# A change to a kernel

A Trainium2 kernel in Tile. Each change is traced through the code before it is run; then its result is given, and at the end why.

## The inputs

From the reference program:

~~~python
D_MODEL = 1024
BATCH = 1
SEQ = 1024
DEPTH = 1
SSM_GROUP = 16
SSM_GROUPS = D_MODEL // 32
SSM_WIDTH = SSM_GROUP * SSM_GROUPS
SSM_STATE = 64
DT_MIN = 1e-3
DT_MAX = 1e-1
FOX_HEAD_DIM = 64
FOX_HEADS = D_MODEL // 128
FOX_WIDTH = FOX_HEADS * FOX_HEAD_DIM
Q_BLOCK = 128
MEM_LEN = 256
MEM_HEADS = 4
MEM_HEAD_DIM = 128
MEM_WIDTH = MEM_HEADS * MEM_HEAD_DIM
FFN_HIDDEN = -(-8 * D_MODEL // (3 * 256)) * 256
N_BRANCHES = 2
RMS_EPS = 1e-6
SPLIT_Q = SSM_WIDTH
SPLIT_K = SPLIT_Q + FOX_WIDTH
SPLIT_V = SPLIT_K + FOX_WIDTH
SPLIT_F = SPLIT_V + FOX_WIDTH
SPLIT_G = SPLIT_F + FOX_HEADS
IN_WIDTH = SPLIT_G + N_BRANCHES * D_MODEL
kernel_name = "hybrid_s5_fox_gated_block"
~~~

The reference program's inputs, by name, type and shape:

~~~text
x: float32 [1, 1024, 1024]
mem: float32 [1, 256, 1024]
norm_mix: float32 [1, 1024]
w_in: float32 [1, 1024, 4104]
b_forget: float32 [1, 8]
lam_re: float32 [1, 32, 64]
lam_im: float32 [1, 32, 64]
log_dt: float32 [1, 32]
b_re: float32 [1, 32, 64, 16]
b_im: float32 [1, 32, 64, 16]
c_re: float32 [1, 32, 16, 64]
c_im: float32 [1, 32, 16, 64]
d_skip: float32 [1, 512]
w_glu: float32 [1, 512, 2048]
w_fox_o: float32 [1, 512, 1024]
w_mix_out: float32 [1, 1024, 1024]
norm_mem_q: float32 [1, 1024]
norm_mem_kv: float32 [1, 1024]
w_mem_q: float32 [1, 1024, 512]
w_mem_kv: float32 [1, 1024, 1024]
w_mem_o: float32 [1, 512, 1024]
norm_ffn: float32 [1, 1024]
w_ffn_in: float32 [1, 1024, 5632]
w_ffn_out: float32 [1, 2816, 1024]
norm_final: float32 [1024]
~~~

## The kernel

This version passes the check below. Parts that the changes do not touch are left out, as marked.

~~~python
from collections import namedtuple
from contextlib import ExitStack
import concourse.bass as bass
import concourse.tile as tile
from concourse import mybir
from concourse.masks import make_identity
from concourse._compat import with_exitstack
F32 = mybir.dt.float32
F32R = mybir.dt.float32r
I32 = mybir.dt.int32
BF16 = mybir.dt.bfloat16
AF = mybir.ActivationFunctionType
# ... lines 13 to 16 left out
P = 128
D = 1024
L = 1024
# ... lines 20 to 22 left out
DH = 64
ML = 256
MH = 4
FH = 2816
EPS = 1e-6
SLOT = 1040
WSLOT = 1088
# ... lines 30 to 38 stand in the diff
Fm Fn G D0 D1 D2 F0 F1 D3 F2 F3 X24 Qm Qn R-1 Tm0 Tm1 Tm2 Tm3 Em0 Em1 W0 Em2 Em3 X6 W1 K0 D4 W2 K1 Q0 M D5 W3 j0 Q1 R0 k0 F4 K2 Q2 j1 W4 k1 S0v K3 F5 Q3 R1 j2 S1v W5 k2 V0 D6 j3 S2v k3 V1 S3v F6 | F7 D7 L T00 E00 T01 E01 T02 E02 T03 E03 W6 Q4 Q5 R2
T04 E04 T05 E05 V2 D8 T06 E06 T07 E07 W7 V3 S4v S5v W8 v D9 U00 Q6 Q7 R3 S6v S7v W9 Da u00
T10 E10 T11 E11 U10 Wa T12 E12 T13 E13 Db u10 T14 E14 U20 Wb T15 E15 T16 E16 T17 E17 u20 U30 P0 u30 P1 U01 P2 u01 U11 u11 P3 U21 P4 u21 U31 P5 u31
"""
EXTRA = (5, 8, 8, 10, 11, 11, 14, 15, 15, 17, 18, 18, 21, 22, 22, 24, 24, 25, 25, 28, 29, 29, 31)
MAGIC = 12582912.0
RSQRT_BITS = 1597463007.0
# ... lines 46 to 52 left out
MULT = [*range(1, 9), *range(0, 128, 8), *range(0, 1024, 128)]
# ... lines 54 to 62 left out
class Act:
    def __init__(self, pool, tag, bufs, nk, n, kg=2, name="a", lazy=False):
        self.kg, self.width = kg, D // kg
        def mk(s, k, h):
            return pool.tile([P, D], F32R, tag=tag, bufs=bufs, name=f"{name}{s}{k}_{h}") \
                .rearrange("p (k c) -> p k c", k=kg)
        def half(h):
            for k in range(nk // kg):
                for s, t in (("h", self.hi), ("l", self.lo)):
                    t[k][h] = mk(s, k, h)
        n_h = n // self.width
        self.hi, self.lo = [[[None] * n_h for _ in range(nk // kg)] for _ in range(2)]
        self.half = half
# ... lines 76 to 87 left out
def weave(main, side, lead=0):
    n, m, done = len(main) - lead, len(side), 0
    for i, f in enumerate(main):
# ... lines 91 to 95 left out
class Shared:
    def __init__(self, pool):
        self.pool = pool
    def tmp(self, name, dt=F32):
        return self.pool.tile([P, D], dt, tag="tmp", bufs=6, name=name)
    def half(self, name, dt=F32):
        return self.pool.tile([P, 512], dt, tag="half", bufs=8, name=name)
class Block:
    BANKS = {"mm": 3, "sc": 2, "pv": 2, "misc": 1}
    def __init__(self, ctx, tc):
        self.tc, self.nc = tc, tc.nc
        nc = self.nc
        self.V, self.A, self.G, self.T, self.S = nc.vector, nc.scalar, nc.gpsimd, nc.tensor, nc.sync
        self.const = ctx.enter_context(tc.tile_pool(name="const", bufs=1))
        self.small = ctx.enter_context(tc.tile_pool(name="small", bufs=3))
        self.wpool = ctx.enter_context(tc.tile_pool(name="wpool", bufs=4))
        self.dram = ctx.enter_context(tc.tile_pool(name="dram", bufs=1, space=DRAM))
# ... lines 113 to 119 left out
    def bank(self, tag=None):
        if tag is None:
            self.nbank = (self.nbank + 1) % 5
            tag = ("mm", "sc", "mm", "sc", "mm")[self.nbank]
        return self.psum.tile([P, 512], F32, tag=tag, bufs=self.BANKS[tag], name=tag)
    def wload(self, src, pool_lo=False):
        cols = src.shape[-1]
        raw = self.wpool.tile([P, SLOT], F32, tag="raw", bufs=2, name="raw")
        self.S.dma_start(raw[:, :cols], src)
        hi = self.wpool.tile([P, WSLOT], F32R, tag="whi", name="whi")
        lo = self.wpool.tile([P, WSLOT], F32R, tag="wlo", name="wlo")
        self.split(hi[:, :cols], lo[:, :cols], raw[:, :cols], pool_lo)
        return hi, lo
    def wblock(self, src, nk, pool_lo=False):
        n = src.shape[-1]
        return tuple(t[:, :n].rearrange("p (k c) -> p k c", k=nk) for t in self.wload(src, pool_lo))
    def mm3(self, ps, lh, ll, rh, rl, first, last):
        T = self.T
        T.matmul(ps, lh, rh, start=first, stop=False)
        T.matmul(ps, lh, rl, start=False, stop=False)
        T.matmul(ps, ll, rh, start=False, stop=last)
    def gemm_t(self, ps, wh, wl, act, h, nk, k0=0):
        for k in range(nk):
            rh, rl = act.rhs(k, h)
            self.mm3(ps, wh[:, k0 + k, :], wl[:, k0 + k, :], rh, rl, k == 0, k == nk - 1)
    def split(self, hi, lo, src, pool_lo=False):
        self.A.copy(hi, src)
        (self.G if pool_lo else self.V).tensor_sub(lo, src, f32(hi))
    def rstd(self, src):
        ss = self.small.tile([P, 2], F32, name="ss")
        for i in range(2):
            self.A.activation(self.junk, src[:, 512 * i:512 * i + 512], AF.Square, scale=1.0 / 32, accum_out=ss[:, i:i + 1])
        return self.rsqrt(ss, parts=2)
    def rsqrt(self, ms, parts=1):
        G, n = self.G, ms.shape[-1] // parts
# ... lines 155 to 159 left out
        G.tensor_tensor(out=r, in0=v, in1=self.mhalf[:, 0:n], op=ALU.pow)
        G.tensor_tensor(out=t, in0=r, in1=r, op=ALU.mult)
        G.tensor_tensor(out=t, in0=t, in1=v, op=ALU.mult)
        G.tensor_scalar(out=t, in0=t, scalar1=-0.5, scalar2=1.5, op0=ALU.mult, op1=ALU.add)
        G.tensor_tensor(out=r, in0=t, in1=r, op=ALU.mult)
        return r
    def rsqrt_dve(self, a, b):
        V = self.V
        v, m, ri = [self.small.tile([P, 1], dt, name=s) for s, dt in (("fv", F32), ("fm", F32), ("fr", I32))]
        r = f32(ri)
        V.tensor_scalar(out=v, in0=a, scalar1=b, scalar2=None, op0=ALU.add)
        V.tensor_scalar(out=ri, in0=v.bitcast(I32), scalar1=-0.5, scalar2=RSQRT_BITS, op0=ALU.mult, op1=ALU.add)
        V.tensor_scalar(out=m, in0=v, scalar1=-0.5, scalar2=None, op0=ALU.mult)
        for _ in range(3):
# ... lines 174 to 176 left out
    def bcast_gain(self, pool, g):
        gb = pool.tile([P, D], F32, tag="gbc", bufs=1, name="gbc")
        self.S.dma_start(gb, g.partition_broadcast(P))
        return gb
    def norm_scale(self, xs, src, r, gb, pool=False):
# ... lines 182 to 187 left out
        ps = self.bank(bank)
# ... lines 189 to 199 left out
        ps = self.bank("misc")
        one = self.ident.bitcast(BF16)
        for _ in range(n):
            self.T.matmul(ps[:, :2 * P], one[:, :P], one, start=True, stop=True)
    def exp_parts(self, tile_, X):
        V = self.V
        xc, k, r, p = [tile_(s) for s in ("xc", "k", "r", "p")]
        V.tensor_scalar(out=xc, in0=X, scalar1=-87.0, scalar2=88.0, op0=ALU.max, op1=ALU.min)
        V.tensor_scalar(out=k, in0=xc, scalar1=INV_LN2, scalar2=MAGIC, op0=ALU.mult, op1=ALU.add)
        V.tensor_scalar(out=k, in0=k, scalar1=-MAGIC, scalar2=None, op0=ALU.add)
        V.scalar_tensor_tensor(out=r, in0=k, scalar=-LN2_HI, in1=xc, op0=ALU.mult, op1=ALU.add)
        V.scalar_tensor_tensor(out=r, in0=k, scalar=-LN2_LO, in1=r, op0=ALU.mult, op1=ALU.add)
        V.tensor_scalar(out=p, in0=r, scalar1=EXP_C[0], scalar2=None, op0=ALU.mult)
# ... lines 213 to 215 left out
        V.tensor_scalar(out=ib, in0=k, scalar1=127.0, scalar2=8388608.0, op0=ALU.add, op1=ALU.mult)
        return p, f32(ib)
    def sincos(self, pool, tmp_pool, X, n, tag):
        V = self.V
# ... lines 220 to 222 left out
        V.tensor_scalar(out=k, in0=X, scalar1=INV_2PI, scalar2=MAGIC, op0=ALU.mult, op1=ALU.add)
        V.tensor_scalar(out=k, in0=k, scalar1=-MAGIC, scalar2=None, op0=ALU.add)
        V.scalar_tensor_tensor(out=h, in0=k, scalar=-TWO_PI_1, in1=X, op0=ALU.mult, op1=ALU.add)
        V.scalar_tensor_tensor(out=h, in0=k, scalar=-TWO_PI_2, in1=h, op0=ALU.mult, op1=ALU.add)
        V.scalar_tensor_tensor(out=h, in0=k, scalar=-TWO_PI_3, in1=h, op0=ALU.mult, op1=ALU.add)
        V.tensor_scalar(out=h, in0=h, scalar1=0.5, scalar2=None, op0=ALU.mult)
        V.tensor_mul(h2, h, h)
        V.tensor_scalar(out=s, in0=h2, scalar1=SIN_C[0], scalar2=None, op0=ALU.mult)
        for a in SIN_C[1:]:
            V.scalar_tensor_tensor(out=s, in0=s, scalar=a, in1=h2, op0=ALU.add, op1=ALU.mult)
        V.scalar_tensor_tensor(out=s, in0=s, scalar=1.0, in1=h, op0=ALU.add, op1=ALU.mult)
        V.tensor_scalar(out=c, in0=h2, scalar1=COS_C[0], scalar2=None, op0=ALU.mult)
        for a in COS_C[1:]:
            V.scalar_tensor_tensor(out=c, in0=c, scalar=a, in1=h2, op0=ALU.add, op1=ALU.mult)
        sn, cs = tl("sn"), tl("cs")
        V.scalar_tensor_tensor(out=sn, in0=c, scalar=1.0, in1=s, op0=ALU.add, op1=ALU.mult)
        V.tensor_scalar(out=sn, in0=sn, scalar1=2.0, scalar2=None, op0=ALU.mult)
        V.tensor_mul(cs, s, s)
        V.tensor_scalar(out=cs, in0=cs, scalar1=-2.0, scalar2=1.0, op0=ALU.mult, op1=ALU.add)
        return sn, cs, s
@with_exitstack
def hybrid_block_kernel(ctx: ExitStack, tc: tile.TileContext, x, mem, norm_in, w_u, w_qk, w_v, w_gate, b_forget,
                        ssm_par, w_glu, w_fox_o, w_mix_out, norm_mem_q, w_mem_q, w_mem_kv, w_mem_o,
                        norm_ffn, w_ffn_in, w_ffn_out, norm_final, out):
    B = Block(ctx, tc)
    nc, V, A, G, T, S = B.nc, B.V, B.A, B.G, B.T, B.S
# ... lines 249 to 255 left out
    gate_d = B.dram.tile([2 * D, L], F32, name="gate_d")
# ... lines 257 to 262 left out
    big = ctx.enter_context(tc.tile_pool(name="big", bufs=16))
    uT = Act(big, "big", 16, 8, L, name="u")
    with tc.tile_pool(name="ssm", bufs=1) as sp:
        s5 = S5(B, sp, ssm_par)
        with tc.tile_pool(name="xin", bufs=1) as xp:
            stage_in(B, xp, s5, x, mem, norm_in, w_u, w_mem_kv, uT, u_d, kv_d)
        with tc.tile_pool(name="qp", bufs=1, reuse_waits="tile") as qp:
            stage_ssm(B, s5, qp, uT, w_gate, gate_d, u_d, y_d, yo_d, w_ffn_in, f_d)
    sh = Shared(ctx.enter_context(tc.tile_pool(name="sh", bufs=1, reuse_waits="tile")))
    glu = Glu(B, sh, big, yo_d, w_glu, gate_d)
    with tc.tile_pool(name="fox", bufs=1, reuse_waits="tile") as fp:
        Fox(B, fp, sh, uT, w_qk, w_v, b_forget[0], cum_d, rd_d, att_d).run(
            glu, mix_sums(B, sh, w_mix_out, ms_d))
    with tc.tile_pool(name="st2", bufs=1, reuse_waits="tile") as s2:
        stage_tail(B, big, s2, sh, xt, glu, att_d, gate_d, kv_d, w_fox_o, w_mix_out, ms_d, f_d, norm_mem_q, w_mem_q,
                   w_mem_o, norm_ffn[0], w_ffn_in, w_ffn_out, norm_final, out)
def stage_in(B, xp, s5, x, mem, norm_in, w_u, w_mem_kv, uT, u_d, kv_d):
    V, A, T, S, small = B.V, B.A, B.T, B.S, B.small
    junk = xp.tile([P, D], BF16, name="junk")
    mT = Act(xp, "mT", 4, 8, ML, kg=4, name="m")
    tiles, ss, rs, raw, w, ps, us, kv = {}, {}, {}, {}, {}, {}, [], []
    names = {"m": -2, "n": -1, **{str(t): t for t in range(NT)}}
    gain = xp.tile([P, 16], F32, name="gain")
    def fetch(t):
        tiles[t] = xp.tile([P, D], F32, tag="xt", bufs=8, name="xt")
        S.dma_start(tiles[t], mem[(t + 2) * P:(t + 3) * P, :] if t < 0 else x[t * P:(t + 1) * P, :])
# ... lines 289 to 299 left out
    def scale(t, on):
# ... lines 301 to 328 left out
    def wget(i):
        raw[i] = xp.tile([P, D], F32, tag="raw", bufs=2, name="rawx") if i % 4 > 1 else \
            B.wpool.tile([P, SLOT], F32, tag="raw", bufs=2, name="raw")[:, :D]
        S.dma_start(raw[i], w_mem_kv[i] if i < 8 else w_u[i - 8])
    def wsplit(i, pool):
        hl = [B.wpool.tile([P, WSLOT], F32R, tag=t_, name=t_)[:, :D] for t_ in ("whi", "wlo")]
# ... lines 335 to 348 left out
    def keys_out(h):
        if not kv:
            kv.extend(xp.tile([P, D], F32R, tag="kv", bufs=4, name="kv") for _ in range(4))
        cs = slice(h * ML, (h + 1) * ML)
# ... lines 353 to 372 left out
    def ssm_in(q, h):
        ps["u", q, h] = B.bank("mm")
        B.gemm_t(ps["u", q, h], *w[8 + q], uT, h, 8)
    def ssm_out(q, h):
# ... lines 377 to 379 left out
        A.copy(uv[:, :, 64 * h:64 * h + 64], ps.pop(("u", q, h)).rearrange("p (c t) -> p t c", t=8))
# ... lines 381 to 383 left out
    half = lambda a: (-1 if a[0] == "m" else int(a[0]), int(a[1]))
    acts = {"F": lambda a: fetch(names[a]), "G": lambda a: S.dma_start(gain, norm_in), "Q": lambda a: square(names[a]),
            "R": lambda a: root(int(a)), "M": lambda a: spread(), "S": lambda a: scale(names[a[0]], a[1:]),
            "T": lambda a: turn(*half(a)), "E": lambda a: evac(*half(a)),
# ... lines 388 to 390 left out
            "u": lambda a: ssm_out(int(a[0]), int(a[1])), "L": lambda a: s5.load(),
            "P": lambda a: next(prep, None), "X": lambda a: B.warm(int(a))}
    def take(steps):
        for step in steps.split():
            acts[step[0]](step[1:])
    first, rest = ORDER_IN.split("|")
    A.activation(junk[:, 0:2], B.mhalf, AF.Square)
    with B.tc.manual_schedule():
        take(first)
    B.tc.no_sync_barrier()
    take(rest)
def ffn_operands(B, pool, w_ffn_in, f_d, j):
    V, S = B.V, B.S
    r = {}
    def fetch():
        for i in range(2):
            r[i] = pool.tile([P, D], F32, name=f"fr{i}")
            S.dma_start(r[i], w_ffn_in[j, i])
    def put(n, src):
        st = pool.tile([P, D], F32R, tag="fst", bufs=2, name="fst")
        B.split(st[:, :512], st[:, 512:], src)
# ... lines 412 to 417 left out
    return [fetch] + [lambda n=n: step(n) for n in (1, 2, 3, 5, 6, 4, 7)]
def y_operands(B, pool, y_d, yo_d, p):
    V, S = B.V, B.S
    r = {}
    def fetch():
        for h in range(2):
            r[h] = pool.tile([P, D], F32, name=f"fr{h}")
            for q in range(2):
                S.dma_start(r[h][:, 512 * q:512 * q + 512].rearrange("p (t c) -> p t c", t=4),
                            y_d[2 * p + q, 4 * h:4 * h + 4].rearrange("t m g c -> (m g) t c"))
    def put(n, src):
        st = pool.tile([P, D], F32R, tag="fst", bufs=2, name="fst")
        B.split(st[:, :512], st[:, 512:], src)
# ... lines 431 to 443 left out
    return [fetch] + [lambda n=n: step(n) for n in (1, 2, 5, 7, 6, 3)]
def stage_ssm(B, s5, qp, uT, w_gate, gate_d, u_d, y_d, yo_d, w_ffn_in, f_d):
    A, S = B.A, B.S
    s5.qp = qp
    w, gs = {}, {}
    def gate(j, h):
        if h == 0:
            w[j] = B.wblock(w_gate[j], 8)
        ps = B.bank()
        B.gemm_t(ps, *w[j], uT, h, 8)
        if h == 0:
            gs[j] = qp.tile([P, D], F32, tag="gs", bufs=2, name="gs")
        done = A.activation(by_step(gs[j], h), columns_of(ps), AF.Sigmoid).ins
        if h == 1:
            A.dma_start(gate_d[j * P:(j + 1) * P, :], gs.pop(j))
        return done
    gates = [lambda j=j, h=h: gate(j, h) for j in range(16) for h in range(2)]
    s5.weights(0)
    todo = {}
    for q in range(4):
        todo[4 + 7 * q] = [lambda q=q: s5.turn_weights(q)]
        todo[5 + 7 * q] = [lambda q=q: s5.states(q, u_d)] + ([lambda q=q: s5.weights(q + 1)] if q < 3 else [])
        todo[9 + 7 * q] = [lambda q=q: s5.out(q), lambda q=q: s5.store(q, y_d)]
# ... lines 467 to 469 left out
    for i, f in enumerate(gates):
        for g in todo.get(i, []):
            g()
        if i in EXTRA:
            with B.tc.issue_after(done):
                for _ in range(EXTRA.count(i)):
                    extra.pop(0)()
# ... lines 477 to 479 left out
def mix_sums(B, sh, w_mix_out, ms_d):
    w = {}
    def fetch(p):
        w[p] = sh.tmp("wm1"), sh.tmp("wm2")
        for i in range(2):
            B.S.dma_start(w[p][i], w_mix_out[2 * p + i])
    def sums(p, part):
        w1, w2 = w[p]
        b11, b12, b21, b22 = w1[:, :512], w1[:, 512:], w2[:, :512], w2[:, 512:]
        for n, o, i in ((5, b11, b12), (7, b12, b22), (6, b22, b11), (4, b21, b22))[2 * part:2 * part + 2]:
            B.V.tensor_add(o, o, i)
            B.S.dma_start(ms_d[n, p // 2][:, 512 * (p % 2):512 * (p % 2) + 512], o)
    return [[lambda p=p: fetch(p) for p in range(4)], [lambda p=p, i=i: sums(p, i) for p in range(4) for i in range(2)]]
def stage_tail(B, big, s2, sh, x, glu, att_d, gate_d, kv_d, w_fox_o, w_mix_out, ms_d, f_d, g_cols, w_mem_q, w_mem_o, g_ffn,
               w_ffn_in, w_ffn_out, g_fin, out):
    nc, V, A, G, T, S, small, ident = B.nc, B.V, B.A, B.G, B.T, B.S, B.small, B.ident
    NS2 = 16
    def bslot(dt=F32, name="b"):
        return big.tile([P, D], dt, tag="big", name=name)
    def slot(dt=F32, name="t"):
        return s2.tile([P, D], dt, tag="t", bufs=NS2, name=name)
    tmp = sh.tmp
    def load(src, name):
        t_ = sh.half(name)
        S.dma_start(t_, src)
# ... lines 505 to 534 stand in the diff
        def op(n):
            src = {1: a11, 2: a12, 5: a21, 6: a11, 3: a12, 4: a22}.get(n)
            if n == 7:
                src = sh.half("m7")
                V.tensor_sub(src, a11, a21)
            elif n == 5:
                V.tensor_sub(a21, a22, a21)
            elif n == 6:
                V.scalar_tensor_tensor(out=a11, in0=a21, scalar=-1.0, in1=a11, op0=ALU.mult, op1=ALU.subtract)
            elif n == 3:
                V.scalar_tensor_tensor(out=a12, in0=a11, scalar=-1.0, in1=a12, op0=ALU.mult, op1=ALU.subtract)
            late = p == 1 or p == 2 and n not in (3, 4)
            t_ = (bslot if late else slot)(F32R, "mo")
            ops[n, p] = t_[:, :512], t_[:, 512:]
            B.split(*ops[n, p], src)
        return [(i, p, lambda n=n: op(n)) for i, n in enumerate((1, 2, 7, 5, 6, 3, 4))]
    def drain(n):
# ... lines 552 to 591 stand in the diff
    msets = [[B.bank(t_) for t_ in tags] for tags in (("mm", "mm", "mm", "sc"), ("misc", "pv", "pv", "sc"))]
    wm = {}
    def residual(t):
        H[t] = bslot(name=f"h{t}")
        S.dma_start(H[t], x[t])
    def mix_weights(n):
        for q in range(2):
            raw = B.wpool.tile([P, SLOT], F32, tag="raw", bufs=2, name="raw")[:, :D]
            if n > 3:
                S.dma_start(raw, ms_d[n, q])
            else:
                for i in range(2):
                    S.dma_start(raw[:, 512 * i:512 * i + 512],
                                w_mix_out[2 * (2 * q + i) + (n > 1)][:, 512 * (n > 2):512 * (n > 2) + 512])
            hl = [B.wpool.tile([P, WSLOT], F32R, tag=t_, name=t_)[:, :D] for t_ in ("whi", "wlo")]
            B.split(*hl, raw)
            for i in range(2):
                wm[n, 2 * q + i] = [t_[:, 512 * i:512 * i + 512] for t_ in hl]
    def mix(n, p, i):
        hi, lo = ops[n, p]
        wh, wl = wm[n, p]
        ps = msets[n in (2, 7, 4)][i]
        gi = slice(i * P, (i + 1) * P)
        for k, (l_, r_) in enumerate(((hi, wh), (hi, wl), (lo, wh))):
# ... lines 616 to 621 left out
        V.tensor_tensor(out=h, in0=h, in1=msets[n in (2, 7, 4)][i], op=op)
# ... lines 623 to 625 left out
    def norm_rows(t):
        xs = xss[t] = bslot(name="xs")
        V.tensor_scalar(out=xs, in0=H[t], scalar1=B.rstd(H[t]), scalar2=None, op0=ALU.mult)
    def norm_cols(half, k):
        ps = B.bank(("misc", "pv", "pv")[k % 3])
        for i in range(4):
            T.transpose(ps[:, i * P:(i + 1) * P], xss[4 * half + i][:, k * P:(k + 1) * P], ident)
        g = gcol[:, k:k + 1]
        hi, lo = u2.rhs(k, half)
        A.activation(hi, ps, AF.Copy, scale=g)
        V.scalar_tensor_tensor(out=lo, in0=ps, scalar=g, in1=f32(hi), op0=ALU.mult, op1=ALU.subtract)
    mix_weights(1)
    drain(2)
# ... lines 639 to 641 left out
    for m, n in enumerate(MORDER[:5]):
        for p in range(4):
            for i in range(4):
                mix(n, p, i)
            drain(3)
# ... lines 647 to 652 left out
    u2.half(0)
    steps = [(n, i) for n in (4, 3) for i in range(4)]
    for m, (n, i) in enumerate(steps):
# ... lines 656 to 663 left out
        if m % 4 == 3:
            wq += [B.wblock(w_mem_q[h], 8) for h in range(len(wq), len(wq) + 2)]
    u2.half(1)
    qT = Act(big, "big", 16, 4, L, name="mq")
    def mem_q(h, hf):
        ps = B.bank()
        B.gemm_t(ps, *wq[h], u2, hf, 8)
        B.split(*qT.rhs(h, hf), ps)
# ... lines 672 to 679 left out
    kth, ktl, vh, vl = [slot(F32R, "kv") for _ in range(4)]
    gf = B.bcast_gain(s2, g_ffn)
    sc = float(DH * 2) ** -0.5
    pts, oT, pes = {}, {}, {}
    def mem_scores(hf, b, tt):
        t = 4 * hf + tt
        pe = sh.half("pe")
        mx = small.tile([P, 2], F32, name="mx")
        sm = small.tile([P, 2], F32, name="sm")
        ps = B.bank("mm")
# ... lines 690 to 694 left out
        V.tensor_reduce(out=mx, in_=ps.rearrange("p (h k) -> p h k", h=2), axis=AX.X, op=ALU.max)
        V.tensor_scalar(out=mx, in0=mx, scalar1=-sc, scalar2=None, op0=ALU.mult)
        for i in range(2):
            A.activation(pe[:, i * ML:(i + 1) * ML], ps[:, i * ML:(i + 1) * ML], AF.Exp, bias=mx[:, i:i + 1],
                         scale=sc, accum_out=sm[:, i:i + 1])
        V.reciprocal(sm, sm)
        pev = pe.rearrange("p (h k) -> p h k", h=2)
        G.tensor_tensor(out=pev, in0=pev, in1=sm.unsqueeze(2).to_broadcast([P, 2, ML]), op=ALU.mult)
        pes[hf, b, tt] = pe
    def mem_turn(hf, b, tt):
        pe = pes.pop((hf, b, tt))
        if tt == 0:
            pts[b] = [(tmp("pth", F32R), tmp("ptl", F32R)) for _ in range(2)]
        pt = B.bank("misc")
        for i in range(4):
            T.transpose(pt[:, i * P:(i + 1) * P], pe[:, i * P:(i + 1) * P], ident)
        for i in range(2):
            hi, lo = [p_.rearrange("p (k c) -> p k c", k=2)[:, :, tt * P:(tt + 1) * P] for p_ in pts[b][i]]
            B.split(hi, lo, pt[:, 2 * i * P:2 * (i + 1) * P].rearrange("p (k c) -> p k c", k=2))
    def mem_values(hf, b):
        if b == 0:
            oT[hf] = [[(bslot if hf else slot)(F32R, n) for _ in range(2)] for n in ("oh", "ol")]
        oh, ol = oT[hf]
        for i in range(2):
            ps = B.bank("pv")
            for kt in range(2):
                cs = slice(kt * 512 + (2 * b + i) * P, kt * 512 + (2 * b + i + 1) * P)
                ks = slice(512 * kt, 512 * kt + 512)
                B.mm3(ps, vh[:, cs], vl[:, cs], pts[b][i][0][:, ks], pts[b][i][1][:, ks], kt == 0, kt == 1)
            B.split(oh[b][:, i * 512:(i + 1) * 512], ol[b][:, i * 512:(i + 1) * 512], ps)
# ... lines 725 to 734 left out
    steps = [(hf, b, tt) for hf in range(2) for b in range(2) for tt in range(4)]
# ... lines 736 to 771 left out
        ps = [B.turn(xs, b, ("misc", "pv")[b]) for b in range(2)]
# ... lines 773 to 786 left out
        V.scalar_tensor_tensor(out=a12, in0=a11, scalar=-1.0, in1=a12, op0=ALU.mult, op1=ALU.subtract)
# ... lines 788 to 797 left out
    raws, wts, ev = {}, {}, {}
    def w_fetch(j):
        raws[j] = B.wpool.tile([P, SLOT], F32, tag="raw", bufs=2, name="raw")[:, :D], tmp("rawb")
# ... lines 801 to 807 left out
    def ring(tag):
        return lambda dt, name: B.wpool.tile([P, WSLOT], dt, tag=tag, name=tag)[:, :D]
    def wpair():
        return [B.wpool.tile([P, WSLOT], F32R, tag=t_, name=t_)[:, :D] for t_ in ("whi", "wlo")]
# ... lines 812 to 862 left out
        V.scalar_tensor_tensor(out=c1, in0=c1, scalar=-1.0, in1=b3, op0=ALU.mult, op1=ALU.subtract)
# ... lines 864 to 867 left out
        V.scalar_tensor_tensor(out=g[:, :512], in0=b1, scalar=-1.0, in1=a0, op0=ALU.mult, op1=ALU.mult)
# ... lines 869 to 879 left out
    def gated(p):
        ge, go = gs.pop(2 * p), gs.pop(2 * p + 1)
        a11, a21, a12, a22 = ge[:, :512], ge[:, 512:], go[:, :512], go[:, 512:]
        s24, s3 = slot(name="s24"), sh.half("s3")
        for n, a_ in ((1, a11), (2, a12), (4, a22)):
            S.dma_start(c_d[n, p], a_)
        V.tensor_sub(s3, a11, a21)
        V.tensor_sub(a21, a22, a21)
        V.scalar_tensor_tensor(out=s24[:, :512], in0=a21, scalar=-1.0, in1=a11, op0=ALU.mult, op1=ALU.subtract)
        V.scalar_tensor_tensor(out=s24[:, 512:], in0=s24[:, :512], scalar=-1.0, in1=a12, op0=ALU.mult,
                               op1=ALU.subtract)
        for n, a_ in ((7, s3), (5, a21), (6, s24[:, :512]), (3, s24[:, 512:])):
            S.dma_start(c_d[n, p], a_)
# ... lines 893 to 935 left out
    for j in range(2, NF):
# ... lines 937 to 945 left out
        if j % 2:
            out_fetch(j // 2, f.ins)
        else:
            gated(j // 2 - 1)
# ... lines 950 to 954 left out
    def o_get(m):
        n, p = seq[m]
        r_ = slot(name="or")
# ... lines 958 to 964 left out
        hl = wpair() if m < 4 else (bslot(F32R, "oh"), bslot(F32R, "ol"))
        B.split(*hl, r_)
        ops[m] = hl
    def o_mm(m, i):
        n, p = seq[m]
        hi, lo = ops[m]
        ps = sets[n in (2, 7, 4)][i]
        gi = slice(i * P, (i + 1) * P)
        for k, (l_, r_) in enumerate(((hi, hi), (hi, lo), (lo, hi))):
# ... lines 974 to 979 left out
        V.tensor_tensor(out=h, in0=h, in1=sets[n in (2, 7, 4)][i], op=op)
    def square(t, c):
        return A.activation(B.junk, Hf[t][:, 512 * c:512 * c + 512], AF.Square, scale=1.0 / 32,
                     accum_out=ssq[:, 2 * t + c:2 * t + c + 1])
    def finish(t):
        r = B.rsqrt(ssq[:, 2 * t:2 * t + 2], parts=2)
        for c in range(2):
            cs = slice(512 * c, 512 * c + 512)
# ... lines 988 to 992 left out
    sets = [[B.bank(t_) for t_ in ("sc", "sc", "misc", "mm")]]
# ... lines 994 to 998 left out
    gated(NP - 1)
    out_sums(NP - 1, 1)
    gfin = B.bcast_gain(s2, g_fin)
    sets.append([B.bank(t_) for t_ in ("mm", "mm", "pv", "pv")])
    for m, (n, p) in enumerate(seq):
# ... lines 1004 to 1009 left out
        if n < 3 and p in (2, 4, 6, 8):
            t = 4 * (n - 1) + p // 2 - 1
            Hf[t] = slot(name="hf")
# ... lines 1013 to 1021 left out
    h0, h1 = slice(0, 512), slice(512, D)
    rs, hg = {}, {}
    for i in range(2):
        raw = B.wpool.tile([P, SLOT], F32, tag="raw", bufs=2, name="hg")
        hg[2 * i], hg[2 * i + 1] = raw[:, h0], raw[:, h1]
    def gained(t, out_, cs):
        V.tensor_mul(out_, Hf[t][:, cs], gfin[:, cs])
    def scaled(t, on, cs):
        src = Hf[t][:, cs] if cs is h0 else hg[t]
        if on is A:
            A.activation(Hf[t][:, cs], src, AF.Copy, scale=rs[t])
        else:
            V.tensor_scalar(out=Hf[t][:, cs], in0=src, scalar1=rs[t], scalar2=None, op0=ALU.mult)
    def store(t, cs, q=S):
# ... lines 1036 to 1046 left out
    V.tensor_scalar(out=part, in0=ssq[:, 6:7], scalar1=EPS, scalar2=None, op0=ALU.add)
    with B.tc.manual_schedule():
# ... lines 1049 to 1056 left out
        store(0, slice(0, D))
# ... lines 1058 to 1060 left out
        store(1, slice(0, D))
# ... lines 1062 to 1064 left out
        store(2, slice(0, D))
        rs[3] = B.rsqrt_dve(part, ssq[:, 7:8])
        scaled(3, V, h1)
        store(3, h1)
        scaled(3, A, h0)
        store(3, h0, A)
# ... lines 1071 to 1087 stand in the diff
        for i, n in enumerate(names):
            self.w[j, n] = [t[:, 256 * i:256 * i + 256].rearrange("p (k c) -> p k c", k=2) for t in pair]
    def sums(self, j):
        G = self.B.G
# ... lines 1092 to 1097 stand in the diff
        wh, wl = self.w.pop((j, n))
        for k in range(2):
            hi, lo = self.y[n, k]
            for i, (l_, r_) in enumerate(((wh, hi), (wh, lo), (wl, hi))):
                self.B.T.matmul(ps, l_[:, k, :], r_, start=first and k == 0 and i == 0, stop=k == 1 and i == 2,
                                skip_group_check=True)
    def steps(self, j):
        B, ev = self.B, self.ev
        early = j < 2
        def p1():
            ev[j, 1] = B.bank("mm")
            self.out[j] = self.sh.tmp("sg")
            self.prod(j, 1, ev[j, 1], True)
            B.A.copy(self.out[j][:, :512], ev[j, 1])
        def p2():
            b2 = B.bank("mm" if j < 3 else "sc")
            self.prod(j, 2, b2, True)
            B.V.tensor_add(self.out[j][:, :512], self.out[j][:, :512], b2)
        def p6():
            self.prod(j, 6, ev[j, 1], False)
            B.A.copy(self.out[j][:, 512:], ev[j, 1])
        def p7():
            ev[j, 3] = B.bank("mm" if early else "pv")
            self.prod(j, 7, ev[j, 3], True)
        def p5():
            if early:
                t = self.sh.tmp("gv")
                self.val[j] = t[:, :512], t[:, 512:]
            else:
                self.val[j] = [self.sh.half("gv") for _ in range(2)]
            v = self.val[j][1]
            self.prod(j, 5, ev[j, 1], False)
            B.A.copy(v, ev[j, 1])
# ... lines 1131 to 1150 stand in the diff
    def load(self):
        raw = self.sp.tile([P, 1584 + len(MULT)], F32, name="par")
        self.B.S.dma_start(raw, self.raw)
        v3 = lambda o: raw[:, o:o + 256].rearrange("p (j n) -> p j n", j=16)
        self.par = raw[:, 0:48]
        self.cT, self.braw = [v3(48), v3(304)], [v3(560), v3(816)]
        self.dm = raw[:, 1072:1584].rearrange("p (g m) -> p g m", g=GRP)
        self.mult = raw[:, 1584:]
    def prepare(self, xp):
        B, sp, cT, bb, par = self.B, self.sp, self.cT, self.braw, self.par
        V, A, G = B.V, B.A, B.G
# ... lines 1162 to 1166 left out
        V.scalar_tensor_tensor(out=dt, in0=p_, scalar=1.0, in1=s_, op0=ALU.add, op1=ALU.mult)
# ... lines 1168 to 1177 left out
        V.scalar_tensor_tensor(out=R.rearrange("p j k -> p (j k)"), in0=p_, scalar=1.0, in1=s_, op0=ALU.add, op1=ALU.mult)
# ... lines 1179 to 1185 left out
        sn, cs, sh = [t_.rearrange("p (j k) -> p j k", j=16)
# ... lines 1187 to 1192 left out
        for t_, tr in zip(self.la, (cs, sn)):
            V.tensor_mul(t_, R, tr[:, :, 0:8])
        for t_, s2 in zip(self.ld, self.la):
# ... lines 1196 to 1200 left out
        V.tensor_mul(t1, sh[:, :, 0], sh[:, :, 0])
# ... lines 1202 to 1234 left out
    def slot(self, name, bufs=1):
        return self.qp.tile([P, D], F32, tag=name, bufs=bufs, name=name)
    def weights(self, q):
        B, t2 = self.B, self.t2
        V, A, G = B.V, B.A, B.G
        j4 = slice(4 * q, 4 * q + 4)
# ... lines 1241 to 1253 left out
        Gm = self.slot("Gm", 2)
# ... lines 1255 to 1257 left out
        for o in range(2):
            G.tensor_tensor(out=gv[0], in0=bpow(self.la[0], 8), in1=bvec(self.cT[o], 8), op=ALU.mult)
            G.tensor_tensor(out=gv[1], in0=bpow(self.la[1], 8), in1=bvec(self.cT[1 - o], 8), op=ALU.mult)
            for two in range(2):
                h = slice(64 * two, 64 * two + 64)
# ... lines 1263 to 1282 left out
    def turn_weights(self, q):
        B = self.B
        V, A, G, T, S = B.V, B.A, B.G, B.T, B.S
# ... lines 1286 to 1305 left out
    def states(self, q, u_d):
        B, t2 = self.B, self.t2
        V, A, G, T, S = B.V, B.A, B.G, B.T, B.S
# ... lines 1309 to 1360 left out
class Fox:
# ... lines 1362 to 1364 left out
    def values_of_v(self, fetches, sums):
# ... lines 1366 to 1379 left out
        for b, (c0, n) in ((1, (256, 264)), (0, (0, 256))):
            for t in range(NT):
# ... lines 1382 to 1397 left out
                if i in (1, 2, 3, 4, 10, 12, 13, 14):
                    if i < 8:
                        sums.pop(0)()
                    else:
                        with B.tc.issue_after(self.logged):
                            sums.pop(0)()
                if i in (3, 5):
                    fetches[2 + i // 5]()
    def log_forget(self):
        B, fp, V, S = self.B, self.fp, self.B.V, self.B.S
        bfb = self.bfb
        both = self.sh.half("logf"), self.sh.half("logf")
        tmp = [t_[:, 64 * i:64 * i + 64] for t_ in both for i in range(8)]
        xl, ax, ee, s_, s2 = tmp[:5]
        V.tensor_tensor(out=xl.rearrange("p (t h) -> p t h", t=NT), in0=self.fl,
# ... lines 1413 to 1415 left out
        pp, sc = B.exp_parts(lambda s: tmp[5 + "xc k r p ib".split().index(s)], ax)
        V.scalar_tensor_tensor(out=ee, in0=pp, scalar=1.0, in1=sc, op0=ALU.add, op1=ALU.mult)
# ... lines 1418 to 1426 left out
        self.logged = V.scalar_tensor_tensor(out=xl, in0=ee, scalar=-2.0, in1=xl, op0=ALU.mult, op1=ALU.add).ins
        self.logf = xl
    def cumulate(self):
        B, fp, xl = self.B, self.fp, self.logf
        V, A, G, T, S = B.V, B.A, B.G, B.T, B.S
        cum = fp.tile([NH, L], F32, tag="num", name="cum")
        ones8 = self.sh.half("ones8")[0:NH]
        G.memset(ones8, 1.0)
        for b in range(2):
            ps = B.bank(("misc", "pv")[b])
# ... lines 1437 to 1443 left out
        for b in range(2):
            cs = slice(512 * b, 512 * b + 512)
# ... lines 1446 to 1448 left out
    def setup(self):
        fp, G = self.fp, self.B.G
        self.hb = [[self.sh.tmp("hb", F32R) if i == 0 else fp.tile([P, L], F32R, name=f"hb{s}") for s in range(4)]
# ... lines 1452 to 1465 left out
    def project(self, h):
# ... lines 1467 to 1469 left out
        def load():
            raw = B.wpool.tile([P, SLOT], F32, tag="raw", bufs=2, name="raw")[:, :D]
            S.dma_start(raw, self.w_qk[h])
            wh = B.wpool.tile([P, WSLOT], F32R, tag="whi", name="whi")[:, :D]
            wl = B.wpool.tile([P, WSLOT], F32R, tag="wlo", name="wlo")[:, :D]
            B.split(wh, wl, raw)
            self.pj[h] = [t.rearrange("p (k c) -> p k c", k=8) for t in (wh, wl)]
        def part(hf, k):
            if k == 0:
                self.pj[h, hf] = B.bank("mm")
# ... lines 1480 to 1482 left out
        def evac(hf):
            cs = slice(512 * hf, 512 * hf + 512)
            S.dma_start(f32(K1[64:66, cs]), self.cum_d[h][:, cs])
            S.dma_start(f32(Q1[66:68, cs]), self.cum_d[h][:, cs])
            ps = self.pj.pop((h, hf))
            A.activation(Q1[0:64, cs], ps[0:64, :], AF.Copy, scale=0.125)
# ... lines 1489 to 1492 left out
            A.activation(Q2[0:64, cs], ps[0:64, :], AF.Copy, scale=0.125)
            A.copy(K2[64:128, cs], ps[64:128, :])
        return Projection(load, [lambda hf=hf, k=k: part(hf, k) for hf in range(2) for k in range(8)],
                          [lambda: evac(0), lambda: evac(1)])
    def row_max(self, h):
        B = self.B
        K1, K2, Q1, Q2 = self.hb[h % 2]
        def unit(qb, b):
# ... lines 1501 to 1505 left out
            ps = B.bank("misc" if qb%2 else "mm")
            B.T.matmul(ps[:, :n], Q1[0:68, qb * P:(qb + 1) * P], K1[0:68, 512 * b:512 * b + n], start=True, stop=True)
            if b == qb // 4:
                B.V.tensor_tensor_reduce(out=B.junk[:, :n], in0=ps[:, :n], in1=self.tri[:, 512 - n:512], scale=1.0,
# ... lines 1510 to 1513 left out
    def max_row(self, h):
        B = self.B
        mc = self.mc.pop(h)
        B.V.tensor_tensor(out=mc[:, 0, :], in0=mc[:, 0, :], in1=mc[:, 1, :], op=ALU.max)
        pm = B.bank("misc")
# ... lines 1519 to 1522 left out
    def scores(self, h, qc, kt):
        B, fp = self.B, self.fp
        V, A, G, T = B.V, B.A, B.G, B.T
        K1, K2, Q1, Q2 = self.hb[h % 2]
        off = max(0, kt * P - 512 * qc)
        q = slice(512 * qc + off, 512 * qc + 512)
        k = slice(kt * P, (kt + 1) * P)
        ps = B.bank("sc")
        T.matmul(ps[:, off:], K1[0:69, k], Q1[0:69, q], start=True, stop=False)
        T.matmul(ps[:, off:], K2[:, k], Q2[:, q], start=False, stop=True)
        if kt * P >= 512 * qc:
            V.tensor_add(ps[:, off:off + P], ps[:, off:off + P], self.trk)
# ... lines 1535 to 1541 stand in the diff
        else:
            A.copy(ph[:, off:], pf[:, off:])
            V.tensor_sub(pl[:, off:], pf[:, off:], f32(ph[:, off:]))
        self.hi_todo.append((h, qc, kt, off, ph, pl))
    def values_hi(self):
        u = h, qc, kt, off, ph, pl = self.hi_todo.pop(0)
        self.lo_todo.append(u)
        if kt == 0:
            if qc == 0:
                self.num[h] = self.fp.tile([65, L], F32, tag="num", name="num")
            self.pvs[h, qc] = self.B.bank("pv")
        ps = self.pvs[h, qc]
        va, vl = self.vh[kt // 2][:, kt % 2, h, :], self.vl[kt // 2][:, kt % 2, h * DH:(h + 1) * DH]
        self.B.T.matmul(ps[0:65, off:], va, ph[:, off:], start=kt == 0, stop=False)
        self.B.T.matmul(ps[0:64, off:], vl, ph[:, off:], start=False, stop=False)
    def values_lo(self):
        h, qc, kt, off, ph, pl = self.lo_todo.pop(0)
        ps = self.pvs[h, qc]
        last = kt == 4 * qc + 3
        self.B.T.matmul(ps[0:65, off:], self.vh[kt // 2][:, kt % 2, h, :], pl[:, off:], start=False, stop=last)
# ... lines 1562 to 1565 left out
    def finish(self, h):
        B, S = self.B, self.B.S
        num = self.num.pop(h)
# ... lines 1569 to 1573 left out
        self.spread[h] = S.dma_start(rb, self.rd_d[h].partition_broadcast(64)).ins
# ... lines 1575 to 1577 left out
        B.split(hi, lo, num[0:64, :])
        for i, a in enumerate((hi, lo)):
            S.dma_start(self.att_d[i, h * DH:(h + 1) * DH, :], f32(a))
    def run(self, glu, extra):
        B, fp, S = self.B, self.fp, self.B.S
        self.values_of_v(*extra)
        self.setup()
        def load_y(n):
# ... lines 1586 to 1591 stand in the diff
            pro[h].load()
        for f in pro[0].parts[:8] + pro[0].evac[:1] + pro[0].parts[8:] + pro[0].evac[1:]:
            f()
        for f in pro[1].parts[:8] + pro[1].evac[:1]:
            f()
        weave(pro[1].parts[8:], self.row_max(0))
# ... lines 1598 to 1600 left out
        for h in range(NH):
            side = {i: [] for i in range(12)}
            late = h == NH - 2
            if late:
                for i, f in enumerate(pro[h + 1].parts[8:]):
                    side[i // 2].append(f)
                side[3].append(pro[h + 1].evac[1])
            if h + 1 < NH:
                for i, f in enumerate(self.row_max(h + 1)):
                    side[(RSLOT_LATE if late else RSLOT)[i]].append(f)
                side[9].append(lambda: self.max_row(h + 1))
            if h + 2 < NH:
                n = 8 if h + 3 == NH else 16
                for i, f in enumerate(pro[h + 2].parts[:n]):
# ... lines 1615 to 1618 left out
            if h + 3 < NH:
                side[5].append(pro[h + 3].load)
            if late:
                for i, n in YLATE:
                    side[i].append(lambda n=n: load_y(n))
                side[GSLOT[0]].append(lambda: glu.load(0))
# ... lines 1625 to 1632 stand in the diff
            for i, u in enumerate(units):
                self.scores(h, *u)
                for f in side[i]:
                    f()
                if len(self.hi_todo) > 2:
                    self.values_hi()
# ... lines 1639 to 1644 left out
def _laid_out(inputs):
# ... lines 1646 to 1655 left out
    glu = f["w_glu"][0].reshape(4, 8, 16, 2 * D).transpose(0, 2, 1, 3)[[0, 2, 1, 3]].reshape(512, 2 * D)
    pair = lambda a: a.reshape(16, 2 * 64).T
# ... lines 1658 to 1661 left out
    par = np.concatenate([pair(f["lam_re"][0]), pair(f["lam_im"][0]), np.repeat(f["log_dt"][0].reshape(16, 2), 64, axis=1).T,
# ... lines 1663 to 1667 left out
    out = {
# ... lines 1669 to 1675 left out
        "w_glu": np.concatenate([columns(glu[:, D:], P), columns(glu[:, :D], P)], axis=2),
        "w_fox_o": columns(f["w_fox_o"][0], 2 * P),
# ... lines 1678 to 1688 left out
def kernel(**inputs):
# ... lines 1690 to 1699 left out
    for i, (shape, dtype) in enumerate(_OUTS):
# ... lines 1701 to 1707 left out
~~~

## The check

Each version is built for the chip and then run in the instruction-level simulator with its race detector on. The run must end, and the outputs must be finite and agree with the reference within bounds. A version can fail by a data race, a semaphore race, a deadlock, NaN or inf, wrong values, a read of memory that it has not written, or a refusal by the build. The simulator fills memory that was never written with NaN and refuses most reads of bytes that still belong to an earlier tile. Tile gives a tile its slot at its first write; tiles of one tag take their slots in the order in which the code first writes them, while other ready work may be reordered; a deadlock over slots is found when the kernel is built.

## Change 1, to the kernel above

~~~diff
--- before.py
+++ after.py
@@ -30,9 +30,10 @@
 NEG = -1.0e30
 PSLOT = (0, 0, 1, 2, 3, 3, 4, 5, 5, 6, 7, 8, 9, 10, 10, 11)
 RSLOT = (0, 1, 2, 3, 4, 4, 5, 5, 6, 6, 7, 7)
-YLATE = ((0, 1), (2, 2), (4, 6), (6, 7))
-YLAST = ((0, 5), (1, 3), (2, 4))
-GSLOT = (6, 0, 1, 4, 7, 11)
+YLATE = ((0, 1), (1, 2), (3, 6), (5, 7), (8, 5), (10, 3))
+YLAST = ((0, 4),)
+GSLOT = (6, 0, 1, 3, 4, 6, 7, 8)
+GATE_POOL = True
 POOL_LO = True
 RSLOT_LATE = (0, 1, 2, 3, 4, 4, 5, 5, 6, 6, 7, 7)
 ORDER_IN = """
@@ -505,30 +506,31 @@
         return t_
     fox, sgs, ops, todo = {}, {}, {}, []
     aT = Act(s2, "t", NS2, 4, L, name="at")
-    for k in range(4):
+    fraw, gbs = {}, {}
+    def att_load(k):
         for h in range(2):
             for i, dst in enumerate(aT.rhs(k, h)):
                 S.dma_start(f32(dst), att_d[i, k * P:(k + 1) * P, 512 * h:512 * h + 512])
-    def fox_weights(p):
-        if p > 2:
-            fox[p] = B.wblock(w_fox_o[p], 4)
-            return
-        raw = B.wpool.tile([P, SLOT], F32, tag="raw", bufs=2, name="raw")[:, :D]
-        S.dma_start(raw, w_fox_o[p])
-        pair = [bslot(F32R, "wf") for _ in range(2)]
-        B.split(*pair, raw)
+    def fox_fetch(p):
+        fraw[p] = B.wpool.tile([P, SLOT], F32, tag="raw", bufs=2, name="raw")[:, :D]
+        S.dma_start(fraw[p], w_fox_o[p])
+    def fox_split(p):
+        pair = [bslot(F32R, "wf") for _ in range(2)] if p < 3 else \
+            [B.wpool.tile([P, WSLOT], F32R, tag=tag, name=tag)[:, :D] for tag in ("whi", "wlo")]
+        B.split(*pair, fraw.pop(p))
         fox[p] = [t_.rearrange("p (k c) -> p k c", k=4) for t_ in pair]
-    def fox_part(j):
+    def fox_gates(j):
+        gbs[j] = [load(gate_d[D + j * P:D + (j + 1) * P, 512 * h:512 * h + 512], "gb") for h in range(2)]
+    def fox_half(j, h):
         fh, fl = fox[j // 2]
         o = (j % 2) * P
-        sg = sgs[j] = glu.out.pop(j)
-        for h in range(2):
-            cs = slice(512 * h, 512 * h + 512)
-            po = B.bank(("misc", "sc")[h])
-            B.gemm_t(po, fh[:, :, o:o + P], fl[:, :, o:o + P], aT, h, 4)
-            gb = load(gate_d[D + j * P:D + (j + 1) * P, cs], "gb")
-            V.tensor_mul(gb, gb, po)
-            V.tensor_add(sg[:, cs], sg[:, cs], gb)
+        if h == 0:
+            sgs[j] = glu.out.pop(j)
+        po = B.bank(("misc", "sc")[h])
+        B.gemm_t(po, fh[:, :, o:o + P], fl[:, :, o:o + P], aT, h, 4)
+        gb = gbs[j][h]
+        V.tensor_mul(gb, gb, po)
+        V.tensor_add(sgs[j][:, 512 * h:512 * h + 512], sgs[j][:, 512 * h:512 * h + 512], gb)
     def operands(p):
         e, o = sgs.pop(2 * p), sgs.pop(2 * p + 1)
         a11, a21, a12, a22 = e[:, 512:], e[:, :512], o[:, 512:], o[:, :512]
@@ -552,40 +554,78 @@
         for f in todo[:n]:
             f[2]()
         del todo[:n]
-    later = [[], [], glu.steps(2)[2:]] + [glu.steps(j) for j in range(3, 8)]
-    for j in range(2, 8):
-        if j < 7:
-            glu.load(j + 1)
-        for f in later[j][-5:-2]:
-            f()
-        if j == 2:
-            glu.gate(0)
-            glu.gate(1)
-        drain(2)
-        if j < 7:
-            for f in later[j + 1][:2]:
-                f()
-            glu.sums(j + 1)
-        for f in later[j][-2:]:
-            f()
-        glu.gate(j)
-        drain(2)
-        if j == 2:
-            fox_weights(0)
-        if j > 2:
-            fox_part(j - 3)
-            if j % 2 == 0:
-                fox_weights(j // 2 - 1)
-                todo.extend(operands((j - 3) // 2))
-            drain(4)
-    for j in range(5, 8):
-        if j == 5:
-            fox_weights(3)
-        fox_part(j)
-        if j % 2:
-            todo.extend(operands(j // 2))
-            todo.sort(key=lambda f: f[:2])
-        drain(j - 4)
+    steps = {j: glu.steps(j) for j in range(3, 8)}
+    steps[2] = glu.tail
+    def products():
+        glu.fetch(3)
+        for j in range(3):
+            glu.gates(j)
+        glu.rest(2)
+        for k in range(4):
+            att_load(k)
+        for j in range(2, 8):
+            p6, p7, p5, p3, p4 = steps[j][-5:]
+            if j < 7:
+                glu.split(j + 1, (1, 2, None, 3))
+            p6()
+            if j > 2:
+                glu.gated(j - 1)
+                glu.gates(j)
+            else:
+                fox_fetch(0)
+                fox_split(0)
+            p7()
+            p5()
+            if j == 2:
+                for i in range(2):
+                    glu.gate(i)
+                    for h in range(2):
+                        glu.gate_value(i, h)
+            glu.gate_value(j, 1)
+            if j < 7:
+                glu.sums(j + 1)
+                for f in steps[j + 1][:2]:
+                    f()
+            if j == 2:
+                for i in range(2):
+                    glu.gated(i)
+            drain(1)
+            if j > 2:
+                fox_gates(j - 3)
+            p3()
+            p4()
+            glu.gate_value(j, 0)
+            drain(1)
+            if j < 7:
+                glu.rest(j + 1)
+            if j < 6:
+                glu.fetch(j + 2)
+            if j > 2:
+                fox_half(j - 3, 0)
+                glu.gate(j)
+                drain(1)
+                fox_half(j - 3, 1)
+                if j % 2 == 0:
+                    todo.extend(operands((j - 3) // 2))
+                    fox_fetch(j // 2 - 1)
+                    fox_split(j // 2 - 1)
+                drain(1)
+            else:
+                glu.gate(j)
+        glu.gated(7)
+        fox_fetch(3)
+        fox_split(3)
+        for j in range(5, 8):
+            fox_gates(j)
+            for h in range(2):
+                fox_half(j, h)
+                drain(1)
+            if j % 2:
+                todo.extend(operands(j // 2))
+                todo.sort(key=lambda f: f[:2])
+    with B.tc.manual_schedule():
+        products()
+    B.tc.no_sync_barrier()
     MORDER = (1, 2, 6, 7, 5, 4, 3)
     H = {}
     u2 = Act(s2, "t", NS2, 8, L, name="u2", lazy=True)
@@ -1071,17 +1111,22 @@
 class Glu:
     def __init__(self, B, sh, big, yo_d, w_glu, gate_d):
         self.B, self.sh, self.big, self.yo_d, self.w_glu, self.gate_d = B, sh, big, yo_d, w_glu, gate_d
-        self.y, self.w, self.raw, self.ev, self.out, self.val = {}, {}, {}, {}, {}, {}
+        self.y, self.w, self.raw, self.ev, self.out, self.val, self.ga = {}, {}, {}, {}, {}, {}, {}
     def load_y(self, n):
         for p in range(2):
             t = self.big.tile([P, D], F32R, tag="big", name="yo")
             self.B.S.dma_start(f32(t), self.yo_d[p, n])
             self.y[n, p] = t[:, :512], t[:, 512:]
     def load(self, j):
-        B = self.B
-        raw = self.raw[j] = B.wpool.tile([P, SLOT], F32, tag="raw", bufs=2, name="raw")[:, :D]
-        B.S.dma_start(raw, self.w_glu[j])
+        self.fetch(j)
         self.split(j, (1, 2, None, 3))
+    def fetch(self, j):
+        self.raw[j] = self.B.wpool.tile([P, SLOT], F32, tag="raw", bufs=2, name="raw")[:, :D]
+        self.B.S.dma_start(self.raw[j], self.w_glu[j])
+    def gates(self, j):
+        self.ga[j] = [self.sh.half("ga") for _ in range(2)]
+        for h, ga in enumerate(self.ga[j]):
+            self.B.S.dma_start(ga, self.gate_d[j * P:(j + 1) * P, 512 * h:512 * h + 512])
     def split(self, j, names, pool_lo=False):
         pair = [self.B.wpool.tile([P, WSLOT], F32R, tag=t, name=t)[:, :D] for t in ("whi", "wlo")]
         self.B.split(*pair, self.raw[j], pool_lo)
@@ -1092,6 +1137,7 @@
         b11, b21, b12, b22 = [self.raw[j][:, 256 * i:256 * i + 256] for i in range(4)]
         for d, a in ((b21, b22), (b11, b12), (b12, b22), (b21, b11), (b22, b11)):
             G.tensor_add(d, d, a)
+    def rest(self, j):
         self.split(j, (5, 4, 7, 6), POOL_LO)
         del self.raw[j]
     def prod(self, j, n, ps, first):
@@ -1131,20 +1177,20 @@
             B.V.scalar_tensor_tensor(out=v, in0=v, scalar=-1.0, in1=ev[j, 3], op0=ALU.mult, op1=ALU.subtract)
         def p3():
             self.prod(j, 3, ev[j, 1], False)
-            B.A.activation(self.val[j][0], ev.pop((j, 1)), AF.Copy, scale=-1.0)
+            self.mark = B.A.activation(self.val[j][0], ev.pop((j, 1)), AF.Copy, scale=-1.0).ins
         def p4():
             self.prod(j, 4, ev[j, 3], False)
             B.V.tensor_add(self.out[j][:, 512:], self.out[j][:, 512:], ev.pop((j, 3)))
         return [p1, p2, p6, p7, p5, p3, p4]
+    def gate_value(self, j, h):
+        v = self.val[j][h]
+        self.B.G.tensor_mul(v, v, self.ga[j][h])
     def gate(self, j):
-        B, g = self.B, self.out[j]
-        B.A.activation(g, g, AF.Sigmoid)
+        self.B.A.activation(self.out[j], self.out[j], AF.Sigmoid)
+    def gated(self, j):
         for h, v in enumerate(self.val.pop(j)):
             cs = slice(512 * h, 512 * h + 512)
-            ga = self.sh.half("ga")
-            B.S.dma_start(ga, self.gate_d[j * P:(j + 1) * P, cs])
-            B.G.tensor_mul(v, v, ga)
-            B.V.tensor_mul(g[:, cs], g[:, cs], v)
+            self.B.V.tensor_mul(self.out[j][:, cs], self.out[j][:, cs], v)
 class S5:
     def __init__(self, B, sp, par):
         self.B, self.sp, self.raw = B, sp, par
@@ -1535,7 +1581,7 @@
         ph = self.sh.half("ph", F32R)
         pl = fp.tile([P, 512], F32R, tag="pl", bufs=4, name="pl")
         pf = self.sh.half("pf")
-        A.activation(pf[:, off:], ps[:, off:], AF.Exp)
+        self.exp = A.activation(pf[:, off:], ps[:, off:], AF.Exp).ins
         if (qc, kt) in ((0, 2), (1, 0), (1, 2), (1, 4)):
             V.tensor_copy(ph[:, off:], pf[:, off:])
             G.tensor_sub(pl[:, off:], pf[:, off:], f32(ph[:, off:]))
@@ -1586,6 +1632,7 @@
             with B.tc.issue_after(self.spread[NH - 4]):
                 glu.load_y(n)
         g0, g1, g2 = [glu.steps(j) for j in range(3)]
+        glu.tail = g2
         filler = g0[:5] + g1[:2] + g0[5:] + g1[2:5] + g2[:2] + g1[5:]
         pro = [self.project(h) for h in range(NH)]
         for h in range(3):
@@ -1625,8 +1672,8 @@
             if h == NH - 1:
                 for i, n in YLAST:
                     side[i].append(lambda n=n: load_y(n))
-                for i, f in zip(GSLOT[1:], (lambda: glu.sums(0), lambda: glu.load(1), lambda: glu.sums(1),
-                                            lambda: glu.load(2), lambda: glu.sums(2))):
+                for i, f in zip(GSLOT[1:], (lambda: glu.sums(0), lambda: glu.rest(0), lambda: glu.load(1), lambda: glu.sums(1),
+                                            lambda: glu.rest(1), lambda: glu.load(2), lambda: glu.sums(2))):
                     side[i].append(f)
                 for i, f in enumerate(filler):
                     side[i * 12 // len(filler)].append(f)
~~~

### Trace

1. The diff, hunk by hunk.
 - Constants: `YLATE`, `YLAST` and `GSLOT` move the side work of heads 6 and 7; `GATE_POOL` is new.
 - `stage_tail` helpers: `fox_weights` becomes `fox_fetch`/`fox_split` (tags `raw`, `big`, `whi`, `wlo`). `fox_part` becomes `fox_gates`/`fox_half` (tag `half`, banks `misc` and `sc`). `att_load` wraps the loads into `aT` (tag `t`).
 - The loop `for j in range(2, 8)` becomes `products()` under `manual_schedule()`, with `drain(1)` in several places.
 - `Glu`: `load` splits into `fetch` and `split`; `gates` (tag `half`), `rest`, `gate_value`, `gate` and `gated` are separated.
 - `p3` keeps `.ins` in `self.mark`; `scores` keeps `self.exp`; `run` sets `glu.tail = g2`.

2. Head 6 and 7 slots: is every `y` operand still loaded? `YLATE` names 1, 2, 6, 7, 5, 3 and `YLAST` names 4, which makes seven, each with two `big` tiles: 14 of 16. `GSLOT` has eight entries: the first for `load(0)`, seven for the zipped list of seven. `sums(0)` at 0 precedes `rest(0)` at 1, `load(1)` is at 3, `sums(1)` at 4, `rest(1)` at 6, `load(2)` at 7 and `sums(2)` at 8. `rest(2)` is called in `products()`. All names `w[j, n]` therefore have a writer.

3. `glu.tail`: the slice `g2[:2]` in `filler` copies, so `steps[2]` has seven entries and `[-5:]` gives p6, p7, p5, p3, p4. This matches the unpacking.

4. Raw ring, 2 slots. At the start `raw[2]` is live and `fetch(3)` takes the other. `rest(2)` frees the first, and `fox_fetch(0)` takes it until `fox_split(0)`. At the end of trip 2 `rest(3)` precedes `fetch(4)`. In trip 4 `rest(5)` precedes `fetch(6)`, then `fox_fetch(1)` takes the second slot and is split at once. Two suffice.

5. `whi`/`wlo`, 4 each: in trip j the pairs live are those of j (two) and the first of j+1; `rest(j+1)` comes after p4 of j. For p below 3, `fox_split` takes `big`. No shortage.

6. Halves, 8 slots. `gates(0..2)` take 6. In trip 2, p5 first writes `val[2][1]`, the seventh. Then `gate_value(0, h)` and `gate_value(1, h)` free four, and `val[2][0]` is first written in p3. In trip 3 the live ones are `ga[3]` (2), `val[3]` (2) and `gb` (2), so at most 6. `m7` would be one more. It fits.

7. Does `gate_value(j, 1)` before p3 and p4 change the value? p5 ends with `scalar_tensor_tensor(out=v, ... in1=ev[j, 3])`, and later p3 writes only `val[j][0]` while p4 adds into `out`. `gate_value(j, 0)` follows p3. `gated(j)` follows both `gate(j)` and `gate_value`, and precedes `fox_half(j, ...)`. GpSimd touches only SBUF there: `v` and `ga`. The arithmetic is unchanged.

8. `big` ring, 16: `yo` holds 14 and `wf` of p = 0 holds 2. `fox_split(1)` in trip 4 wants two more, but its place is after `fox_half(1, 1)`, the last reader of `fox[0]`. Closed by that order.

9. PSUM: p1 of j+1 takes `mm` while `ev[j, 1]` is live, two of three. b2 for j of 3 and up takes `sc`, freed by its `tensor_add`. `ev[j, 3]` takes `pv`. No shortage.

10. Tag `tmp`, `bufs=6`. Its writers in `Glu` are `sg` for every j and `gv` for j = 0 and 1. At the first p1 in `products()`, p1 of 3, the live ones are sg0, gv0, sg1, gv1, sg2; sg3 is the sixth. Then `gated(0)` and `gated(1)` free both `gv`. Trip 3, p1 of 4: sg0 to sg4, five. Trip 4, p1 of 5: sg0 to sg5, all six.

11. Trip 5 runs p1 of 6 through `steps[j + 1][:2]`, which writes sg6 with `B.A.copy(self.out[j][:, :512], ev[j, 1])`. It needs sg0 or sg1 free. Is either? In trip 4 `fox_half(1, 1)` finishes sg1, then `todo.extend(operands(0))` queues seven ops in the order 1, 2, 7, 5, 6, 3, 4, and one `drain(1)` follows. Only n = 1 has been issued. In trip 5, between the top and p1 of 6, the calls are `split`, p6, `gated(4)`, `gates(5)`, p7, p5, `gate_value`, `sums(6)`; the first `drain(1)` stands after `f()` of p1 and p2.

12. Who still reads sg0 and sg1? `e` and `o` are those tiles: a11 and a21 lie in sg0, a12 and a22 in sg1. Op 7 reads a11 and a21, op 5 writes a21 from a22, op 6 writes a11, op 3 reads a11 and writes a12, op 4 splits a22. sg0 is last used by op 3, the sixth, and sg1 by op 4, the seventh. sg2 to sg5 are all still awaiting `fox_half` or `operands`. So no slot of six is free.

13. Was the count met before? The old trip 4 ended `drain(4)` and trip 5 had `drain(2)` ahead of p1 of 6: six ops, up to n = 3, so sg0 was free exactly there. The new drains have issued one.

14. Can the remaining ops move ahead of the waiting copy? `with B.tc.manual_schedule(): products()` fixes the code's order. The copy into sg6 is on ScalarE, and ops 2 to 4 pass through `B.split`, whose `A.copy(hi, src)` stands behind it on ScalarE. The Trainium skill's PSUM page has ScalarE's queue as strict FIFO. Thus sg6 waits for sg0's release, and that release needs ScalarE copies behind the wait. The exact meaning of `manual_schedule` is not printed; if it allowed reordering, the ops could pass.

15. Weighing: values, bank use, `raw`, `half` and `big` close. The `tmp` ring needs a seventh tile in trip 5, with the releasing work later in the same order. That is met on every schedule keeping code order and would be found at the build. The forecast is a slot deadlock.

Verdict before the run: it deadlocks (chance of passing: 8 in 100).

### Result

The version deadlocked.

~~~text
DeadlockException: Deadlock detected!
Tile sg_6186 (needed by I-6193, InstTensorCopy from kernel.py::1157) is waiting for a slot of tag 'tmp' of pool 'sh' (bufs=6); all of that tag's slots are held by sg_5438, sg_5543, sg_5693, sg_5868, sg_5951, sg_6064.
If the tiles on a line above must be live at the same time, raise bufs= for their tag or give some of them another tag.
  line 1750, in kernel: with _tile.TileContext(nc) as tc:
~~~

## Trying a fix

Steps 11 to 13 found this. In the message, `sg_6186` is sg6, `InstTensorCopy` I-6193 is its first write in `p1`, and the six holders, `sg_5438` to `sg_6064`, are sg0 to sg5 under `bufs=6`. Six operand ops must precede it; trip 4's closing `drain(1)` has room.

~~~diff
--- before.py
+++ after.py
@@ -610,5 +610,5 @@
                     fox_fetch(j // 2 - 1)
                     fox_split(j // 2 - 1)
-                drain(1)
+                drain(6 if j == 4 else 1)
             else:
                 glu.gate(j)
~~~

Op 3 now precedes sg6, and op 4, at trip 5's first `drain(1)`, frees sg1 for sg7. Tag `t` holds 8 of `aT` and finally 7 ops, of 16; `m7` fits beside `val[4]`. Trip 6 keeps one op, because six there beside 10 `yo` and 2 `wf` would, counted in code order, come to 18 of 16 `big` slots. The risk is a later ring or left-out line that the first deadlock hid; the printed counts close. Chance of passing: 80 in 100.

The patched version passed the check.

The build found no slot deadlock and the check passed in the simulator; nothing was run on a chip. The patch cures the fault: exactly the six ops that sg0's release needs now precede sg6's first write. It gives up the thin spread of p = 0: after trip 5's first `drain(1)`, the other three there find `todo` empty. Draining part of the six in trip 5 before `f()` was another place, not tried.

## Why change 1 failed

By the check's text a tile takes its slot at its first write, and first writes of one tag keep the code's order. So, where `manual_schedule()` fixes the order, a ring that is full at a first write needs the last use of one of its tiles not to wait for work behind that write on its engine, here ScalarE. The kernel before the change met this for `tmp`: `drain(4)` ending trip 4 and the `drain(2)` in trip 5 put six ops before p1 of 6.

On a chip. The build stops while the instructions are being ordered, so no program exists and nothing reaches a chip.

The trace in hindsight. Steps 10 to 13 decided it, and they hold. Step 14 rested on an assumption, admitted there, that `manual_schedule()` keeps code order; the result shows that the releasing ops did not pass the waiting copy. Step 8 stopped at `fox_split(1)` and did not follow the `bslot` tiles that `operands(1)` takes from trip 6. That count matters to a repair: it is why the patched version drains six ops in trip 4 alone.

To carry over. When a change fixes the issue order and thins the drains that release tiles, count for each ring the first writes against the releasing ops issued before them, trip by trip.
